# A change to a kernel

A Trainium2 kernel in Tile. Each change is traced through the code before it is run; then its result is given, and at the end why.

## The inputs

From the reference program:

~~~python
D_MODEL = 1024
BATCH = 1
SEQ = 256
DEPTH = 1
ATTN_HEADS = 8
ATTN_KV_HEADS = 2
ATTN_HEAD_DIM = 128
IDX_HEADS = 4
IDX_HEAD_DIM = 64
TOPK_MAX = 256
Q_BLOCK = 128
ROPE_THETA = 500000.0
ROPE_FRACTION = 4
SSD_EXPAND = 2
SSD_D_INNER = SSD_EXPAND * D_MODEL
SSD_HEAD_DIM = 64
SSD_HEADS = SSD_D_INNER // SSD_HEAD_DIM
SSD_GROUPS = 4
SSD_STATE = 128
SSD_CONV = 4
SSD_CHUNK = 128
SSD_CONV_CH = SSD_D_INNER + 2 * SSD_GROUPS * SSD_STATE
MEM_LEN = 256
MEM_HEADS = 4
MEM_HEAD_DIM = D_MODEL // MEM_HEADS
PEER_HEADS = 8
PEER_N_KEYS = 128
PEER_N_EXPERTS = PEER_N_KEYS * PEER_N_KEYS
PEER_KEY_DIM = 128
PEER_TOPK = 16
PEER_TOKEN_BLOCK = 128
N_BRANCHES = 2
EPS = 1e-6
IN_SPLIT_SIZES = (
    ATTN_HEADS * ATTN_HEAD_DIM,
    ATTN_KV_HEADS * ATTN_HEAD_DIM,
    ATTN_KV_HEADS * ATTN_HEAD_DIM,
    IDX_HEADS * IDX_HEAD_DIM,
    IDX_HEAD_DIM,
    IDX_HEADS,
    SSD_D_INNER,
    SSD_CONV_CH,
    SSD_HEADS,
    N_BRANCHES * D_MODEL,
)
GRID_W = 64
CTX_LEN = 256
def setup_inputs(seed=0):
    out = dict(first_inputs(seed))
    for name, value in second_inputs(seed + 1).items():
        if name != "x":
            out[name + "_2"] = value
    return out
def setup_inputs(seed=0):
    import zlib
    import numpy as np
    out = dict(_drawn_inputs(seed))
    spreads = {}
    factors = {'d_skip': 4.212,
     'ssd_norm_g': 3.249,
     'norm_cross_g': 7.531,
     'norm_mem_g': 6.914,
     'norm_ffn_g': 21.568,
     'norm_final_g': 7.733,
     'ctx_2': 47.303,
     'c_ctx_2': 30.348,
     'hg_norm_2': 11.442,
     'sgu_norm_g_2': 9.429,
     'sgu_norm_b_2': 50.197,
     'b_spatial_2': 10.561,
     'conv_b_2': 35.52,
     'norm_ffn_2': 5.251}
    for name, (base, spread) in spreads.items():
        noise = np.random.default_rng([zlib.crc32(name.encode()), seed]).standard_normal(out[name].shape)
        drawn = base * np.exp(spread * noise) if base else spread * noise
        out[name] = __import__('jax').numpy.asarray(drawn.astype(out[name].dtype))
    for name, factor in factors.items():
        out[name] = (out[name] * factor).astype(out[name].dtype)
    return out
~~~

## The kernel

This version passes the check below. Parts that the changes do not touch are left out, as marked.

~~~python
from contextlib import ExitStack
import concourse.bass as bass
import concourse.tile as tile
from concourse import mybir
from concourse._compat import with_exitstack
F32 = mybir.dt.float32
F32R = mybir.dt.float32r
BF = mybir.dt.bfloat16
I32 = mybir.dt.int32
U32 = mybir.dt.uint32
AF = mybir.ActivationFunctionType
ALU = mybir.AluOpType
AX = mybir.AxisListType
PSUM = bass.MemoryType.PSUM
EPS = 1e-6
# ... lines 16 to 18 left out
VEC = {}
_o = 0
for _n, _w in (
    ("norm_mix_g", 8), ("conv_w", 96), ("conv_b", 24), ("ssd_norm_g", 16), ("norm_cross_g", 8),
    ("norm_mem_g", 8), ("norm_ffn_g", 8), ("c_2", 8), ("c_ctx_2", 8), ("b_ada_2", 48),
    ("norm_mix_2", 8), ("norm_ffn_2", 8), ("hg_norm_2", 4), ("conv_w_2", 198), ("conv_b_2", 22),
    ("b_spatial_2", 4),
):
    VEC[_n] = (_o, _w)
    _o += _w
NVEC = _o
VEC_A = (0, VEC["norm_ffn_2"][0])
VEC_C = (VEC["norm_mix_2"][0], NVEC)
ROW = {}
_o = 0
for _n, _w in (
    ("dt_bias", 32), ("a_log", 32), ("d_skip", 32), ("inv", 24), ("norm_final_g", 1024),
    ("norm_final_2", 1024), ("sgu_norm_g_2", 512), ("sgu_norm_b_2", 512),
):
    ROW[_n] = (_o, _w)
    _o += _w
# ... lines 40 to 46 stand in the diff
    V, S, G, PE = nc.vector, nc.scalar, nc.gpsimd, nc.tensor
    KC = 8
    def dump(name, ap):
        if dbg is not None and name in dbg:
            if ap.dtype != dbg[name].dtype:
                ap = ap.bitcast(dbg[name].dtype)
            nc.sync.dma_start(dbg[name], ap)
    const = ctx.enter_context(tc.tile_pool(name="const", bufs=1))
# ... lines 55 to 67 stand in the diff
        return tmp[0].tile(list(shape), dt, name=name, tag=name, bufs=bufs)
    def PM(name="pm"):
        return mm.tile([128, 512], F32, name=name, tag="mm")
    def PT(name="pt"):
        return tp.tile([128, 512], F32, name=name, tag="tp")
    ident = const.tile([128, 128], F32, name="ident")
    nc.sync.dma_start(ident, I["ident"])
    nhalf = const.tile([128, 8], F32, name="nhalf")
    V.memset(nhalf, -0.5)
    env = {}
    def cs(o):
        return env["cst"][:, o:o + 128]
    def vc(n):
        o, w = VEC[n]
        return env["vec"][:, o - env["v0"]:o - env["v0"] + w]
    def load_consts(pool, rng):
        env["cst"] = pool.tile([128, NCST], F32, name="cst", tag="cst", bufs=1)
        env["vec"] = pool.tile([128, rng[1] - rng[0]], F32, name="vec", tag="vec", bufs=1)
        env["v0"] = rng[0]
        nc.sync.dma_start(env["vec"], I["vec"][:, rng[0]:rng[1]])
        nc.sync.dma_start(env["cst"], I["cst"])
    def row(n):
        o, w = ROW[n]
        return I["rows"][0:1, o:o + w].to_broadcast([128, w])
# ... lines 92 to 104 left out
    def raw_load(src, shape):
        r = stream.tile(list(shape), F32, name="raw", tag="raw", bufs=3)
        nc.sync.dma_start(r, src)
        return r
# ... lines 109 to 111 left out
        for kq in range(KQ):
# ... lines 113 to 116 left out
    def proj_t(wd, x, evac):
        n = wd.shape[3]
        pb = [PM(), PM()]
        for k, wh, wl, nk in wchunks(wd):
            hi, lo = x(k)
            for t in range(2):
                o = pb[t][:, 0:n]
                ts = slice(t * 128, t * 128 + 128)
                PE.matmul(o, hi[:, ts], wh, start=k == 0, stop=False)
                PE.matmul(o, hi[:, ts], wl, start=False, stop=False)
                PE.matmul(o, lo[:, ts], wh, start=False, stop=k == nk - 1)
        for t in range(2):
            evac(t, pb[t][:, 0:n])
    def mm_f(wd, x, pool):
        pb = [pool(), pool()]
        for k, wh, wl, nk in wchunks(wd):
            hi, lo = x(k)
            for b in range(4):
                o = pb[b // 2][:, (b % 2) * 256:(b % 2) * 256 + 256]
                ns = slice(b * 128, b * 128 + 128)
                PE.matmul(o, wh[:, ns], hi, start=k == 0 and b % 2 == 0, stop=False)
                PE.matmul(o, wh[:, ns], lo, start=False, stop=False)
                PE.matmul(o, wl[:, ns], hi, start=False, stop=k == nk - 1 and b % 2 == 1)
        return [q.rearrange("p (b t) -> p b t", b=2) for q in pb]
    def proj_f(wd, x, evac):
        for i, q in enumerate(mm_f(wd, x, PM)):
            evac(i, q)
# ... lines 144 to 150 stand in the diff
        for i, ps in enumerate(parts):
            for j, p in enumerate(ps):
# ... lines 153 to 164 stand in the diff
            t = PT()
            tv = t.rearrange("p (b t) -> p b t", b=2)
            for j in range(2):
                for tt in range(2):
                    PE.transpose(tv[:, j, tt * 128:tt * 128 + 128], src(tt, 2 * kp + j), ident)
            for j in range(2):
                k = 2 * kp + j
                g = gain(k) if gain is not None else None
                if g is None:
                    S.copy(hi(k), tv[:, j])
                    V.tensor_sub(lo(k), tv[:, j], hi(k))
                elif bias is None:
                    S.activation(hi(k), tv[:, j], AF.Identity, scale=g)
                    V.scalar_tensor_tensor(lo(k), tv[:, j], g, hi(k).bitcast(F32),
                                           op0=ALU.mult, op1=ALU.subtract)
                else:
                    y = T1()
                    V.tensor_scalar(y, tv[:, j], g, bias(k), op0=ALU.mult, op1=ALU.add)
                    S.copy(hi(k), y)
                    V.tensor_sub(lo(k), y, hi(k))
    def norm_fm(src, pool, tags, gain, bias=None, name=""):
        rs = rstd([[src[:, t]] for t in range(2)], 1024, name)
        xn = []
        for t in range(2):
            x = T4("xn")
            V.tensor_scalar(x, src[:, t], rs[:, t:t + 1], None, op0=ALU.mult)
            xn.append(x)
        hi = pool.tile([128, 8, 256], F32R, name=tags[0], tag=tags[0])
        lo = pool.tile([128, 8, 256], F32R, name=tags[1], tag=tags[1])
        to_fm(lambda tt, k: xn[tt][:, k * 128:k * 128 + 128], lambda k: hi[:, k], lambda k: lo[:, k],
              8, gain, bias)
        return hi, lo
    def softmax(lg, n, w, nm="sx"):
        mx = SM([128, n], nm + "m", bufs=3)
        sm = SM([128, n], nm + "s", bufs=3)
        V.tensor_reduce(mx, lg, axis=AX.X, op=ALU.max, negate=True)
        for i in range(n):
            S.activation(lg[:, i], lg[:, i], AF.Exp, bias=mx[:, i:i + 1], accum_out=sm[:, i:i + 1])
# ... lines 203 to 214 stand in the diff
        tmp[0] = pa.enter_context(tc.tile_pool(name="tA", bufs=2))
        A = pa.enter_context(tc.tile_pool(name="A", bufs=1))
        def B8(name, shape=(128, 8, 256), dt=F32):
            return A.tile(list(shape), dt, name=name, tag="b8", bufs=11)
        h = A.tile([128, 2, 1024], F32, name="h")
        xr = I["x"].rearrange("o (t p) d -> p (o t) d", p=128)
        for t in range(2):
            nc.sync.dma_start(h[:, t], xr[:, t])
        load_consts(A, VEC_A)
        rowA = A.tile([128, 120], F32, name="rowA")
        nc.sync.dma_start(rowA, I["rows"][0:1, 0:120].to_broadcast([128, 120]))
        posi = A.tile([128, 2], I32, name="posi")
        nc.sync.dma_start(posi, I["positions"].rearrange("o (t p) -> p (o t)", p=128),
                          allow_slow_non_contiguous=True)
        cmask = A.tile([128, 2, 256], F32, name="cmask")
        nc.sync.dma_start(cmask, I["cmask"])
        dtb, alog, dsk, inv = rowA[:, 0:32], rowA[:, 32:64], rowA[:, 64:96], rowA[:, 96:120]
        xt = norm_fm(h, xf, ("xhi", "xlo"), lambda k: vc("norm_mix_g")[:, k:k + 1])
        xa = pair(xt)
        dump("xhi", xt[0])
        posf = A.tile([128, 2], F32, name="posf")
        V.tensor_copy(posf, posi)
        ang = A.tile([128, 2, 24], F32, name="ang")
# ... lines 238 to 243 left out
        V.tensor_scalar(kk_, ang, 0.15915494309189535, magic, op0=ALU.mult, op1=ALU.add)
# ... lines 245 to 282 left out
        iw = A.tile([128, 2, 4], F32, name="iw")
# ... lines 284 to 319 left out
        for hp in range(4):
            kv = hp // 2
            pts = []
            for t in range(2):
# ... lines 324 to 331 left out
                V.scalar_tensor_tensor(lv, pv[:, :, 0:sw], 128.0 ** -0.5,
                                       msk[:, t, None, 0:sw].to_broadcast([128, 2, sw]),
                                       op0=ALU.mult, op1=ALU.add)
                softmax(lv, 2, sw)
                pt = PT()
                for j in range(2):
                    for s in range(t + 1):
                        c = (j * (t + 1) + s) * 128
                        PE.transpose(pt[:, c:c + 128], lv[:, j, s * 128:s * 128 + 128], ident)
                st = T2("pT")
                S.copy(st[:, 0:2 * sw], pt[:, 0:2 * sw])
                pts.append(st)
# ... lines 344 to 350 left out
                    PE.matmul(o[:, 128:256], vv(s), pts[1][:, c:c + 128], start=s == 0, stop=s == 1)
            ov = po.rearrange("p (b t) -> p b t", b=2)
            S.copy(ah[:, 2 * hp:2 * hp + 2], ov)
            V.tensor_sub(al[:, 2 * hp:2 * hp + 2], ov, ah[:, 2 * hp:2 * hp + 2])
        dump("ah", ah)
        if stop == "attn":
# ... lines 357 to 385 stand in the diff
        def conv_evac(g):
            dst = T4("cv").rearrange("p (b t) -> p b t", b=4) if g < 4 else bc[:, (g - 4) * 4:(g - 4) * 4 + 4]
            def f(i, p):
                for j in range(2):
                    b = g * 4 + i * 2 + j
                    o = dst[:, i * 2 + j]
                    S.activation(o, p[:, j], AF.Identity, scale=cw[:, b, 3:4], bias=cb[:, b:b + 1])
                    for w in range(3):
                        sh = 3 - w
                        V.scalar_tensor_tensor(o[:, sh:], p[:, j, 0:256 - sh], cw[:, b, w:w + 1], o[:, sh:],
# ... lines 396 to 402 stand in the diff
                        for j in range(4):
                            PE.transpose(q[:, j * 128:j * 128 + 128], dst[:, j, t * 128:t * 128 + 128], ident)
                        V.tensor_copy(xs[t][:, g * 512:g * 512 + 512], q)
                elif g == 4:
                    q = PT()
                    for j in range(4):
                        PE.transpose(q[:, j * 128:j * 128 + 128], dst[:, j, 0:128], ident)
                    V.tensor_copy(bmt, q)
            return f
        for g in (4, 5, 0, 1, 2, 3):
            proj_f(I["w_in"][3 + g], xa, conv_evac(g))
            ada()
        dump("xs0", xs[0])
        dump("bc", bc)
        dt = A.tile([128, 2, 32], F32, name="dt")
        adt = A.tile([128, 2, 32], F32, name="adt")
        eg = A.tile([128, 2, 32], F32, name="eg")
        ax = A.tile([128, 2, 32], F32, name="ax")
        za = A.tile([128, 2, 32], F32, name="za")
        zb = A.tile([128, 2, 32], F32, name="zb")
        def b2(a):
            return a[:, None, :].to_broadcast([128, 2, 32])
        V.tensor_tensor(dt, small[:, :, 324:356], b2(dtb), op=ALU.add)
        V.scalar_tensor_tensor(ax, dt, -1.0, dt, op0=ALU.mult, op1=ALU.max)
        S.activation(ax, ax, AF.Exp, scale=-1.0)
        V.tensor_scalar(za, ax, 2.0, None, op0=ALU.add)
        V.reciprocal(za, za)
        V.tensor_tensor(za, ax, za, op=ALU.mult)
        V.tensor_tensor(zb, za, za, op=ALU.mult)
# ... lines 432 to 435 left out
        V.tensor_tensor(ax, ax, za, op=ALU.mult)
        V.tensor_scalar(dt, dt, 0.0, None, op0=ALU.max)
        V.scalar_tensor_tensor(dt, ax, 2.0, dt, op0=ALU.mult, op1=ALU.add)
# ... lines 439 to 453 left out
        for c in range(2):
# ... lines 455 to 472 left out
            for g in range(4):
                u = T4("u").rearrange("p (h l) -> p h l", h=8)
                V.tensor_tensor(u, cs(C_LE)[:, None, :].to_broadcast([128, 8, 128]),
                                adt[:, c, g * 8:g * 8 + 8, None].to_broadcast([128, 8, 128]), op=ALU.mult)
                for hf in range(2):
                    q = PT()
                    uh = u[:, hf * 4:hf * 4 + 4]
                    PE.matmul(q, cs(C_GT), uh, start=True, stop=True)
                    S.activation(uh, q.rearrange("p (h l) -> p h l", h=4), AF.Exp)
                V.tensor_tensor(u, u, cbm[:, None, g * 128:g * 128 + 128].to_broadcast([128, 8, 128]), op=ALU.mult)
                y = PT()
                for j in range(8):
                    hh = g * 8 + j
                    PE.matmul(y[:, j * 64:j * 64 + 64], u[:, j], xd[:, hh * 64:hh * 64 + 64],
                              start=True, stop=True)
                xg = xs[c][:, g * 512:g * 512 + 512]
                V.tensor_tensor(xg, xg, y, op=ALU.add)
                if c == 1:
                    q = PT()
                    PE.matmul(q, bc[:, 4 + g, 128:256], st[:, g * 512:g * 512 + 512], start=True, stop=True)
                    yo = T2("yo")
                    V.tensor_tensor(xv(yo), xv(q), eg[:, 1, g * 8:g * 8 + 8, None].to_broadcast([128, 8, 64]),
                                    op=ALU.mult)
                    V.tensor_tensor(xg, xg, yo, op=ALU.add)
        dump("y1", xs[1])
        z = [B8(f"z{t}", (128, 2048)) for t in range(2)]
# ... lines 499 to 505 stand in the diff
            ada()
        mk = B8("mk")
        mv = B8("mv", (128, 2, 1024))
        with ExitStack() as pmem:
            mt = B8("mt", (128, 2, 1024))
            mr = I["mem"].rearrange("o (t p) d -> p (o t) d", p=128)
            nc.sync.dma_start(mt, mr)
            rs = rstd([[mt[:, t]] for t in range(2)], 1024, "mem")
            for t in range(2):
                V.tensor_scalar(mt[:, t], mt[:, t], rs[:, t:t + 1], None, op0=ALU.mult)
            mh, ml = B8("mh", dt=F32R), B8("ml", dt=F32R)
            to_fm(lambda tt, k: mt[:, tt, k * 128:k * 128 + 128], lambda k: mh[:, k], lambda k: ml[:, k], 8,
                  lambda k: vc("norm_mem_g")[:, k:k + 1])
            xm = pair((mh, ml))
# ... lines 520 to 525 stand in the diff
                ada()
        gc = A.tile([128, 8], F32, name="gc")
        V.scalar_tensor_tensor(gc, adaf[:, 8:16, 1], 1.0, vc("norm_mix_2"), op0=ALU.add, op1=ALU.mult)
        ct = B8("ct", (128, 2, 1024))
        nc.sync.dma_start(ct, I["ctx"].rearrange("o (t p) d -> p (o t) d", p=128))
        rs = rstd([[ct[:, t]] for t in range(2)], 1024, "ctx")
        for t in range(2):
            V.tensor_scalar(ct[:, t], ct[:, t], rs[:, t:t + 1], None, op0=ALU.mult)
# ... lines 534 to 565 stand in the diff
        yl = [B8(f"yl{i}", dt=F32R) for i in range(2)]
        to_fm(lambda tt, k: xs[tt][:, k * 128:k * 128 + 128], lambda k: yh[k // 8][:, k % 8],
              lambda k: yl[k // 8][:, k % 8], 16, lambda k: vc("ssd_norm_g")[:, k:k + 1])
        dump("yh0", yh[0])
# ... lines 570 to 586 stand in the diff
            g1 = T4("g1").rearrange("p (b t) -> p b t", b=4)
            proj_f(I["w_in"][15 + g], xa, lambda i, p: gate(i, p, g1))
            proj_f(I["w_ssd_branch"][g], lambda k: (yh[k // 8][:, k % 8], yl[k // 8][:, k % 8]),
                   lambda i, p: br1(i, p, g1))
        def add_h(g):
            def f(t, p):
                hs = h[:, t, g * 512:g * 512 + 512]
                V.tensor_tensor(hs, hs, p, op=ALU.add)
            return f
        for g in range(2):
            proj_t(I["w_out"][g], pair((gh, gl)), add_h(g))
        dump("h1", h)
        xt = norm_fm(h, xf, ("xhi", "xlo"), lambda k: vc("norm_cross_g")[:, k:k + 1])
        qx = B8("qx")
        for g in range(2):
            proj_f(I["w_cross_q"][g], pair(xt),
                   lambda i, p, g=g: S.copy(qx[:, g * 4 + i * 2:g * 4 + i * 2 + 2], p))
        oh, ol = B8("oh", dt=F32R), B8("ol", dt=F32R)
        for hh in range(4):
            pT = T4("pT").rearrange("p (m t) -> p m t", m=2)[:, :, 0:256]
            p = PT()
            pv = p.rearrange("p (t m) -> p t m", t=2)
            for t in range(2):
                for j in range(2):
                    PE.matmul(pv[:, t], qx[:, 2 * hh + j, t * 128:t * 128 + 128], mk[:, 2 * hh + j],
# ... lines 612 to 639 left out
    with ExitStack() as pp:
# ... lines 641 to 721 left out
                    cf_ = R.tile([128, 8, 16], BF, name="cf", bufs=1)
# ... lines 723 to 788 left out
        for n, bp in enumerate(order):
# ... lines 790 to 793 left out
            for i in range(2):
# ... lines 795 to 802 left out
                S.copy(ah_, w)
                V.tensor_sub(al_, w, ah_)
                st_, sp_ = n == 0 and i == 0, n == 63 and i == 1
                for hf in range(2):
                    vh, vl = split(r[:, i, hf * 512:hf * 512 + 512], [128, 512])
                    for t in range(2):
                        ts = slice(t * 128, t * 128 + 128)
                        o = yb[t * 2 + hf]
# ... lines 811 to 816 left out
    tmp[0] = ctx.enter_context(tc.tile_pool(name="tC", bufs=2))
    C = ctx.enter_context(tc.tile_pool(name="C", bufs=1))
    def K1(shape, name, bufs=1, dt=F32):
        return C.tile(list(shape), dt, name=name, tag=name, bufs=bufs)
    h0 = K1([128, 2, 512], "h0")
    nc.sync.dma_start(h0, h0d)
    dump("h0", h0)
    load_consts(C, VEC_C)
    x2 = K1([128, 2, 1024], "x2")
# ... lines 826 to 833 stand in the diff
        for hf in range(2):
            xs_ = x2[:, t, hf * 512:hf * 512 + 512]
            V.tensor_tensor(xs_, xs_, yb[t * 2 + hf], op=ALU.add)
    rs = rstd([[x2[:, t]] for t in range(2)], 1024, "fin")
    for t in range(2):
        V.scalar_tensor_tensor(x2[:, t], x2[:, t], rs[:, t:t + 1], nfg, op0=ALU.mult, op1=ALU.mult)
    dump("x2", x2)
    if stop == "B":
        return
    gm1 = K1([128, 8], "gm1")
# ... lines 844 to 976 stand in the diff
        def b4(a):
            return a[:, :, None].to_broadcast([128, 4, 128])
        mu = SM([128, 4], "mu")
        V.tensor_reduce(mu, wv, axis=AX.X, op=ALU.add)
        V.tensor_scalar(mu, mu, 1.0 / 128, None, op0=ALU.mult)
        V.tensor_tensor(wv, wv, b4(mu), op=ALU.subtract)
        q2 = T2("q2")
        V.tensor_tensor(q2, w, w, op=ALU.mult)
        r4 = SM([128, 4], "r4")
        V.tensor_reduce(r4, heads(q2), axis=AX.X, op=ALU.add)
        V.tensor_scalar(r4, r4, 1.0 / 128, EPS, op0=ALU.mult, op1=ALU.add)
        G.tensor_tensor(r4, r4, nhalf[:, 0:4], op=ALU.pow)
        V.tensor_tensor(wv, wv, b4(r4), op=ALU.mult)
        V.tensor_tensor(w, w, sgr[:, 0:512], op=ALU.mult)
        V.tensor_tensor(w, w, sgr[:, 512:1024], op=ALU.add)
        p = PT()
        for hh in range(4):
            hs = slice(hh * 128, hh * 128 + 128)
            PE.matmul(p[:, hs], ws[:, hh], vg[:, t, hs], start=True, stop=True)
        for hh in range(4):
# ... lines 997 to 1002 stand in the diff
    to_fm(lambda tt, k: mix[:, tt, k * 128:k * 128 + 128], lambda k: mh[:, k], lambda k: ml[:, k], 8,
          lambda k: vc("hg_norm_2")[:, k:k + 1] if k < 4 else None)
    def add_x2(t, g, p, gate):
        s_ = T2("gx")
        fs = slice(g * 512, g * 512 + 512)
        V.tensor_tensor(s_, p, gate[:, fs], op=ALU.mult)
        V.tensor_tensor(x2[:, t, fs], x2[:, t, fs], s_, op=ALU.add)
    for g in range(2):
        proj_t(I["w_out_2"][g], pair((mh, ml)), lambda t, p, g=g: add_x2(t, g, p, gb[0]))
# ... lines 1012 to 1014 left out
    xt = norm_fm(x2, xf, ("xhi", "xlo"), lambda k: gm2[:, k:k + 1], lambda k: adaf[:, 24 + k, 0:1])
    cw2, cb2 = vc("conv_w_2").rearrange("p (b w) -> p b w", w=9), vc("conv_b_2")
# ... lines 1017 to 1019 left out
    def up(g):
        wd = raw_load(I["w_down"][g], [128, 2, 1024])
        def f(i, p):
            b = 2 * g + i
            gs_ = K1([128, 256], "gs_", bufs=3)
            ac = K1([128, 256], "ac", bufs=3)
            S.copy(gs_, p[:, 1])
# ... lines 1027 to 1063 left out
        for hf in range(2):
            add_x2(t, hf, dn[t * 2 + hf], gb[1])
    rs = rstd([[x2[:, t]] for t in range(2)], 1024, "out")
# ... lines 1067 to 1073 left out
def layout(inputs):
# ... lines 1075 to 1084 left out
    for k in ("w_attn_branch", "w_ssd_branch", "w_out", "w_cross_q", "w_cross_kv", "w_cross_out", "w_peer_q",
              "w_ada_2", "w_in_2", "w_out_2"):
        r[k] = _blk(a[k][0])
    r["sub_keys"] = np.ascontiguousarray(a["peer_sub_keys"][0].transpose(3, 0, 1, 2).reshape(128, 2048))
    r["peer_u"] = np.ascontiguousarray(a["peer_u"][0].reshape(128, 64, 2, 8, 128).transpose(1, 4, 2, 3, 0))
    r["peer_v"] = np.ascontiguousarray(a["peer_v"][0].reshape(128, 64, 2, 1024).transpose(1, 0, 2, 3))
    wu = a["w_up_2"][0].reshape(1024, 2, 22, 128).transpose(0, 2, 1, 3).reshape(1024, 5632)
    r["w_up"] = _blk(wu)
    r["w_down"] = np.ascontiguousarray(a["w_down_2"][0].reshape(11, 2, 128, 1024).transpose(0, 2, 1, 3))
    r["w_spatial"] = np.ascontiguousarray(a["w_spatial_2"][0].transpose(2, 0, 1))
    r["ctx"] = np.ascontiguousarray(a["ctx_2"])
    def fm(v):
        return v.reshape(-1, 128).T
    parts = {k: fm(a[k].reshape(-1)) for k in VEC if k not in ("conv_w", "conv_w_2", "b_spatial_2")}
    parts["conv_w"] = a["conv_w"][0, :, 0].reshape(4, 24, 128).transpose(2, 1, 0).reshape(128, 96)
    parts["conv_w_2"] = a["conv_w_2"][0].reshape(9, 22, 128).transpose(2, 1, 0).reshape(128, 198)
    parts["b_spatial_2"] = a["b_spatial_2"][0].T
    r["vec"] = np.ascontiguousarray(np.concatenate([parts[k] for k in VEC], axis=1))
    inv = np.concatenate([np.float32(500000.0) ** (np.float32(-2.0) * np.arange(n, dtype=np.float32) / np.float32(2 * n))
                          for n in (16, 8)]).astype(np.float32)
    rows = {k: a[k].reshape(-1) for k in ROW if k != "inv"}
    rows["inv"] = inv
    r["rows"] = np.ascontiguousarray(np.concatenate([rows[k] for k in ROW])[None])
    i = np.arange(128)
    one = [i[:, None] > i, i[:, None] <= i, i[:, None] >= i, i[:, None] < i, np.ones((128, 128))]
# ... lines 1110 to 1125 stand in the diff
    return r
def kernel(**inputs):
    import numpy as _np
    import concourse.bacc as _bacc
    from concourse.bass_utils import run_bass_kernel_spmd as _run
    nc = _bacc.Bacc("TRN2", target_bir_lowering=False, num_devices=1)
    arrays = layout(inputs)
    aps = {n: nc.dram_tensor(n, a.shape, mybir.dt.from_np(a.dtype), kind="ExternalInput").ap()
# ... lines 1134 to 1139 left out
~~~

## The check

Each version is built for the chip and then run in the instruction-level simulator with its race detector on. The run must end, and the outputs must be finite and agree with the reference within bounds. A version can fail by a data race, a semaphore race, a deadlock, NaN or inf, wrong values, a read of memory that it has not written, or a refusal by the build. The simulator fills memory that was never written with NaN and refuses most reads of bytes that still belong to an earlier tile. Tile gives a tile its slot at its first write; tiles of one tag take their slots in the order in which the code first writes them, while other ready work may be reordered; a deadlock over slots is found when the kernel is built.

## Change 1, to the kernel above

~~~diff
--- before.py
+++ after.py
@@ -40,7 +40,7 @@
 NROW = _o
 C_GT, C_LE, C_GE, C_LT, C_ONE = (i * 128 for i in range(5))
 NCST = 5 * 128
-LEVELS = (64, 32, 16, 8, 4, 2, 1)
+LEVELS = (1, 2, 4, 8, 16, 32, 64)
 @with_exitstack
 def block_kernel(ctx, tc, I, out, dbg=None, stop=None):
     nc = tc.nc
@@ -55,13 +55,15 @@
     stream = ctx.enter_context(tc.tile_pool(name="stream", bufs=2))
     xf = ctx.enter_context(tc.tile_pool(name="xf", bufs=1))
     tmp = [None]
+    t2b = [5]
+    t4b = [3]
     mm = ctx.enter_context(tc.tile_pool(name="mm", bufs=4, space=PSUM))
     tp = ctx.enter_context(tc.tile_pool(name="tp", bufs=4, space=PSUM))
     dram = ctx.enter_context(tc.tile_pool(name="dram", bufs=1, space=bass.MemoryType.DRAM))
-    def T4(name="t4", dt=F32):
-        return tmp[0].tile([128, 1024], dt, name=name, tag="t4", bufs=2)
+    def T4(name="t4", dt=F32, shape=(128, 1024)):
+        return tmp[0].tile(list(shape), dt, name=name, tag="t4", bufs=t4b[0])
     def T2(name="t2", dt=F32, shape=(128, 512)):
-        return tmp[0].tile(list(shape), dt, name=name, tag="t2", bufs=3)
+        return tmp[0].tile(list(shape), dt, name=name, tag="t2", bufs=t2b[0])
     def T1(name="t1", dt=F32, shape=(128, 256)):
         return tmp[0].tile(list(shape), dt, name=name, tag="t1", bufs=3)
     def SM(shape, name, dt=F32, bufs=2):
@@ -144,7 +146,7 @@
     def pair(t):
         hi, lo = t
         return lambda k: (hi[:, k], lo[:, k])
-    def rstd(parts, width, name):
+    def rstd(parts, width, name, half=False):
         n = len(parts)
         m = len(parts[0])
         ss = SM([128, n, m], "ss" + name)
@@ -153,12 +155,15 @@
                 w = p.shape[1]
                 S.activation(T4("sq")[:, 0:w], p, AF.Square, accum_out=ss[:, i, j:j + 1])
         rs = SM([128, n], "rs" + name)
+        iw = (0.25 if half else 1.0) / width
         if m == 1:
-            V.tensor_scalar(rs, ss[:, :, 0], 1.0 / width, EPS, op0=ALU.mult, op1=ALU.add)
+            V.tensor_scalar(rs, ss[:, :, 0], iw, EPS, op0=ALU.mult, op1=ALU.add)
         else:
             V.tensor_add(rs, ss[:, :, 0], ss[:, :, 1])
-            V.tensor_scalar(rs, rs, 1.0 / width, EPS, op0=ALU.mult, op1=ALU.add)
+            V.tensor_scalar(rs, rs, iw, EPS, op0=ALU.mult, op1=ALU.add)
         G.tensor_tensor(rs, rs, nhalf[:, 0:n], op=ALU.pow)
+        if half:
+            V.tensor_scalar(rs, rs, 0.5, None, op0=ALU.mult)
         return rs
     def to_fm(src, hi, lo, nblk, gain=None, bias=None):
         for kp in range(nblk // 2):
@@ -203,12 +208,9 @@
         V.reciprocal(sm, sm)
         V.tensor_tensor(lg, lg, sm[:, :, None].to_broadcast([128, n, w]), op=ALU.mult)
     h0d = dram.tile([128, 2, 512], F32, name="h0d")
-    def log_sig(o, f):
-        u = T2("ls")
-        S.activation(u, f, AF.Abs)
-        S.activation(u, u, AF.Exp, scale=-1.0)
-        S.activation(u, u, AF.Ln, bias=1.0)
-        V.scalar_tensor_tensor(o, f, 0.0, u, op0=ALU.min, op1=ALU.subtract)
+    def silu2(o, x, th, xs=None):
+        S.activation(th, x, AF.Tanh, scale=0.5)
+        V.scalar_tensor_tensor(o, th, 1.0, x if xs is None else xs, op0=ALU.add, op1=ALU.mult)
     adaf = const.tile([128, 48, 2], F32, name="adaf")
     hd = dram.tile([128, 2, 1024], F32, name="hd")
     with ExitStack() as pa:
@@ -357,29 +359,35 @@
             return
         cs2 = A.tile([128, 8, 32], F32, name="cs2")
         V.memset(cs2, 0.0)
-        S.activation(cs2[:, :, 0], vc("c_2"), AF.Silu)
-        S.activation(cs2[:, :, 1], vc("c_ctx_2"), AF.Silu)
-        ada_g = [0]
+        ct2 = A.tile([128, 16], F32, name="ct2")
+        cc = env["vec"][:, VEC["c_2"][0]:VEC["c_2"][0] + 16]
+        silu2(ct2, cc, ct2)
+        V.tensor_scalar(cs2[:, :, 0:2], ct2.rearrange("p (c k) -> p k c", c=2), 0.5, None, op0=ALU.mult)
+        ada_st = [0, None]
         def ada():
-            g = ada_g[0]
-            if g == 12:
-                return
-            ada_g[0] += 1
-            p = PT()
-            for kq in range(2):
-                r = raw_load(I["w_ada_2"][g, kq], [128, 4, 512])
-                for j in range(4):
-                    PE.matmul(p[32 * j:32 * j + 32, :], cs2[:, kq * 4 + j], r[:, j], start=kq == 0, stop=kq == 1,
-                              tile_position=(0, 32 * j))
-            ar = T2("ar")
-            S.copy(ar, p)
-            q = PT()
-            for b in range(4):
-                PE.transpose(q[:, b * 128:b * 128 + 128], ar[:, b * 128:b * 128 + 128], ident)
-            ab = adaf[:, g * 4:g * 4 + 4]
-            V.tensor_reduce(ab, q.rearrange("p (b j c) -> p b c j", b=4, c=32)[:, :, 0:2], axis=AX.X, op=ALU.add)
-            V.tensor_tensor(ab, ab, vc("b_ada_2")[:, g * 4:g * 4 + 4, None].to_broadcast([128, 4, 2]), op=ALU.add)
+            g, prev = ada_st
+            if g < 12:
+                p = PT()
+                for kq in range(2):
+                    r = raw_load(I["w_ada_2"][g, kq], [128, 4, 512])
+                    for j in range(4):
+                        PE.matmul(p[32 * j:32 * j + 32, :], cs2[:, kq * 4 + j], r[:, j], start=kq == 0, stop=kq == 1,
+                                  tile_position=(0, 32 * j))
+                ar = T2("ar")
+                S.copy(ar, p)
+                ada_st[0], ada_st[1] = g + 1, ar
+            else:
+                ada_st[1] = None
+            if prev is not None:
+                q = PT()
+                for b in range(4):
+                    PE.transpose(q[:, b * 128:b * 128 + 128], prev[:, b * 128:b * 128 + 128], ident)
+                ab = adaf[:, g * 4 - 4:g * 4]
+                V.tensor_reduce(ab, q.rearrange("p (b j c) -> p b c j", b=4, c=32)[:, :, 0:2], axis=AX.X, op=ALU.add)
+                V.tensor_tensor(ab, ab, vc("b_ada_2")[:, g * 4 - 4:g * 4, None].to_broadcast([128, 4, 2]), op=ALU.add)
         cw, cb = vc("conv_w").rearrange("p (b w) -> p b w", w=4), vc("conv_b")
+        cwb = env["vec"][:, VEC["conv_w"][0]:VEC["conv_w"][0] + 120]
+        V.tensor_scalar(cwb, cwb, 0.5, None, op0=ALU.mult)
         bc = B8("bc")
         xs = [B8(f"xs{t}", (128, 2048)) for t in range(2)]
         bmt = A.tile([128, 512], F32, name="bmt")
@@ -396,7 +404,9 @@
                                                op0=ALU.mult, op1=ALU.add)
                 if i == 0:
                     return
-                S.activation(dst, dst, AF.Silu)
+                th = T4("th").rearrange("p (b t) -> p b t", b=4)
+                S.activation(th, dst, AF.Tanh)
+                V.scalar_tensor_tensor(dst, th, 1.0, dst, op0=ALU.add, op1=ALU.mult)
                 if g < 4:
                     for t in range(2):
                         q = PT()
@@ -499,7 +509,7 @@
         for g in range(4):
             def zf(t, p, g=g):
                 zs = z[t][:, g * 512:g * 512 + 512]
-                S.activation(zs, p, AF.Silu)
+                silu2(zs, p, zs)
                 xg = xs[t][:, g * 512:g * 512 + 512]
                 V.tensor_tensor(xg, xg, zs, op=ALU.mult)
             proj_t(I["w_in"][9 + g], xa, zf)
@@ -520,6 +530,7 @@
             for g in range(2):
                 proj_f(I["w_cross_kv"][g], xm,
                        lambda i, p, g=g: S.copy(mk[:, g * 4 + i * 2:g * 4 + i * 2 + 2], p))
+                ada()
             for g in range(2):
                 proj_t(I["w_cross_kv"][2 + g], xm,
                        lambda t, p, g=g: S.copy(mv[:, t, g * 512:g * 512 + 512], p))
@@ -534,32 +545,43 @@
         ch, cl = B8("ch", dt=F32R), B8("cl", dt=F32R)
         to_fm(lambda tt, k: ct[:, tt, k * 128:k * 128 + 128], lambda k: ch[:, k], lambda k: cl[:, k], 8,
               lambda k: gc[:, k:k + 1], lambda k: adaf[:, k, 1:2])
-        cg, ck, cv = B8("cg", (128, 4, 512)), B8("ck", (128, 4, 512)), B8("cv8", (128, 2, 512))
+        cv = B8("cv8", (128, 2, 512))
+        zer = A.tile([128, 256], BF, name="zer")
+        V.memset(zer, 0.0)
+        ckt = B8("ckt", (128, 4, 512))
         for d in range(2):
-            def cf(t, p, d=d):
-                log_sig(cg[:, d * 2 + t], p)
-                S.activation(ck[:, d * 2 + t], p, AF.Sigmoid, scale=-1.0)
-            proj_t(I["w_in_2"][d], pair((ch, cl)), cf)
+            ck = T4("ck", shape=(128, 4, 256))
+            cd = T4("cd", shape=(128, 4, 256))
+            V.memset(cd[:, :, 0:1] if d else cd[:, :, 255:256], 1.0)
+            def cf(i, p, d=d, ck=ck, cd=cd):
+                th = T2("cth", shape=(128, 2, 256))
+                S.activation(th, p, AF.Tanh, scale=0.5)
+                hs = slice(i * 2, i * 2 + 2)
+                V.tensor_scalar(ck[:, hs], th, -0.5, 0.5, op0=ALU.mult, op1=ALU.add)
+                dst, src = (cd[:, hs, 1:256], th[:, :, 0:255]) if d else (cd[:, hs, 0:255], th[:, :, 1:256])
+                V.tensor_scalar(dst, src, 0.5, 0.5, op0=ALU.mult, op1=ALU.add)
+            proj_f(I["w_in_2"][d], pair((ch, cl)), cf)
+            for hh in range(4):
+                ch_ = cd[:, hh] if d else cd[:, hh, ::-1]
+                V.tensor_tensor_scan(ch_, ch_, zer, 1.0, ALU.mult, ALU.add)
+            V.tensor_tensor(ck, ck, cd, op=ALU.mult)
+            for t in range(2):
+                q = PT()
+                for hh in range(4):
+                    PE.transpose(q[:, hh * 128:hh * 128 + 128], ck[:, hh, t * 128:t * 128 + 128], ident)
+                S.copy(ckt[:, d * 2 + t], q)
         proj_t(I["w_in_2"][2], pair((ch, cl)), lambda t, p: S.copy(cv[:, t], p))
         for d in range(2):
-            for t in range(2):
-                p = PT()
-                PE.matmul(p, cs(C_LT if d else C_GT), cg[:, d * 2 + t], start=True, stop=t != d)
-                if t == d:
-                    PE.matmul(p, cs(C_ONE), cg[:, d * 2 + 1 - t], start=False, stop=True)
-                e = T2("ce")
-                S.activation(e, p, AF.Exp)
-                V.tensor_tensor(ck[:, d * 2 + t], ck[:, d * 2 + t], e, op=ALU.mult)
             p = PT()
             for hh in range(4):
                 hs = slice(hh * 128, hh * 128 + 128)
                 for t in range(2):
-                    PE.matmul(p[:, hs], ck[:, d * 2 + t, hs], cv[:, t, hs], start=t == 0, stop=t == 1)
+                    PE.matmul(p[:, hs], ckt[:, d * 2 + t, hs], cv[:, t, hs], start=t == 0, stop=t == 1)
             hc = T2("hc")
             S.copy(hc, p)
             nc.sync.dma_start(h0d[:, d], hc)
         dump("adaf", adaf)
-        rs = rstd([[xs[t][:, 0:1024], xs[t][:, 1024:2048]] for t in range(2)], 2048, "ssd")
+        rs = rstd([[xs[t][:, 0:1024], xs[t][:, 1024:2048]] for t in range(2)], 2048, "ssd", half=True)
         for t in range(2):
             V.tensor_scalar(xs[t], xs[t], rs[:, t:t + 1], None, op0=ALU.mult)
         yh = [B8(f"yh{i}", dt=F32R) for i in range(2)]
@@ -570,17 +592,17 @@
         gm, gh, gl = B8("gm"), B8("gh", dt=F32R), B8("gl", dt=F32R)
         for g in range(2):
             def gate(i, p, dst):
-                S.activation(dst[:, i * 2:i * 2 + 2], p, AF.Sigmoid)
+                S.activation(dst[:, i * 2:i * 2 + 2], p, AF.Tanh, scale=0.5)
             def br0(i, p, gt):
                 o = gm[:, g * 4 + i * 2:g * 4 + i * 2 + 2]
-                V.tensor_tensor(o, p, gt[:, i * 2:i * 2 + 2], op=ALU.mult)
+                V.scalar_tensor_tensor(o, gt[:, i * 2:i * 2 + 2], 1.0, p, op0=ALU.add, op1=ALU.mult)
             def br1(i, p, gt):
                 sl = slice(g * 4 + i * 2, g * 4 + i * 2 + 2)
                 t = gt[:, i * 2:i * 2 + 2]
-                V.tensor_tensor(t, p, t, op=ALU.mult)
+                V.scalar_tensor_tensor(t, t, 1.0, p, op0=ALU.add, op1=ALU.mult)
                 V.tensor_tensor(gm[:, sl], gm[:, sl], t, op=ALU.add)
-                S.copy(gh[:, sl], gm[:, sl])
-                V.tensor_sub(gl[:, sl], gm[:, sl], gh[:, sl])
+                S.mul(gh[:, sl], gm[:, sl], 0.5)
+                V.scalar_tensor_tensor(gl[:, sl], gm[:, sl], 0.5, gh[:, sl].bitcast(F32), op0=ALU.mult, op1=ALU.subtract)
             g0 = T4("g0").rearrange("p (b t) -> p b t", b=4)
             proj_f(I["w_in"][13 + g], xa, lambda i, p: gate(i, p, g0))
             proj_f(I["w_attn_branch"][g], pair((ah, al)), lambda i, p: br0(i, p, g0))
@@ -826,8 +848,6 @@
     nc.sync.dma_start(x2, hd)
     nfg = K1([128, 1024], "nfg")
     nc.sync.dma_start(nfg, row("norm_final_g"))
-    gla = K1([128, 7, 2, 128], "gla")
-    nc.sync.dma_start(gla, I["gla"])
     lmask = K1([128, 7, 128], "lmask", dt=I32)
     nc.sync.dma_start(lmask, I["lmask"])
     for t in range(2):
@@ -844,133 +864,82 @@
     gm2 = K1([128, 8], "gm2")
     V.scalar_tensor_tensor(gm1, adaf[:, 8:16, 0], 1.0, vc("norm_mix_2"), op0=ALU.add, op1=ALU.mult)
     V.scalar_tensor_tensor(gm2, adaf[:, 32:40, 0], 1.0, vc("norm_ffn_2"), op0=ALU.add, op1=ALU.mult)
-    gb = [K1([128, 1024], "g1b"), K1([128, 1024], "g2b")]
-    for w in range(2):
-        for hf in range(2):
-            p = PT()
-            for j in range(4):
-                dg = T1("dg")
-                V.tensor_scalar(dg[:, 0:128], ident, adaf[:, 16 + 24 * w + hf * 4 + j, 0:1], None, op0=ALU.mult)
-                PE.matmul(p[:, j * 128:j * 128 + 128], cs(C_ONE), dg[:, 0:128], start=True, stop=True)
-            S.copy(gb[w][:, hf * 512:hf * 512 + 512], p)
     xt = norm_fm(x2, xf, ("xhi", "xlo"), lambda k: gm1[:, k:k + 1], lambda k: adaf[:, k, 0:1])
     xa = pair(xt)
-    gF = [K1([128, 2, 512], f"gF{d}") for d in range(2)]
-    kF = [K1([128, 2, 4, 128], f"kF{d}") for d in range(2)]
-    vt = K1([128, 2, 512], "vt")
-    qF = K1([128, 2, 4, 128], "qF")
-    for d in range(2):
-        def fe(t, p, d=d):
-            f = T2("f")
-            S.copy(f, p)
-            log_sig(gF[d][:, t], f)
-            q = PT()
-            for j in range(4):
-                PE.transpose(q[:, j * 128:j * 128 + 128], f[:, j * 128:j * 128 + 128], ident)
-            S.activation(kF[d][:, t], q.rearrange("p (h t) -> p h t", h=4), AF.Sigmoid, scale=-1.0)
-        proj_t(I["w_in_2"][d], xa, fe)
-    def qe(i, p):
-        for t in range(2):
-            o = qF[:, t, i * 2:i * 2 + 2]
-            S.activation(o, p[:, :, t * 128:t * 128 + 128], AF.Silu)
-            V.tensor_scalar(o, o, 128.0 ** -0.5, None, op0=ALU.mult)
-    proj_f(I["w_in_2"][3], xa, qe)
-    proj_t(I["w_in_2"][2], xa, lambda t, p: S.copy(vt[:, t], p))
-    Ss = K1([128, 2, 4, 128], "Ss")
-    E6 = K1([128, 6, 4, 128], "E6")
-    def heads(a):
-        return a.rearrange("p (h t) -> p h t", h=4)
-    for t in range(2):
-        kd = T2("kd")
-        V.tensor_tensor(heads(kd), kF[0][:, t], kF[1][:, t], op=ALU.add)
-        p = PT()
-        for hh in range(4):
-            hs = slice(hh * 128, hh * 128 + 128)
-            PE.matmul(p[:, hs], kd[:, hs], qF[:, t, hh], start=True, stop=True)
-        S.copy(Ss[:, t], heads(p))
-        for li, L in enumerate(LEVELS):
-            pf, pb = PT(), PT()
-            for d, pq in ((0, pf), (1, pb)):
-                for hh in range(4):
-                    hs = slice(hh * 128, hh * 128 + 128)
-                    PE.matmul(pq[:, hs], gF[d][:, t, hs], gla[:, li, d], start=True, stop=True)
-            def half(a, w):
-                return a.rearrange("p (n w l) -> p n w l", w=2, l=L)[:, :, w]
-            def fl(a):
-                return a.rearrange("p h t -> p (h t)")
-            kl, ql = T2("kl"), T2("ql")
-            S.activation(half(kl, 0), half(pf, 0), AF.Exp)
-            S.activation(half(ql, 1), half(pf, 1), AF.Exp)
-            S.activation(half(kl, 1), half(pb, 1), AF.Exp)
-            S.activation(half(ql, 0), half(pb, 0), AF.Exp)
-            for w in range(2):
-                V.tensor_tensor(half(kl, w), half(kl, w), half(fl(kF[w][:, t]), w), op=ALU.mult)
-            V.tensor_tensor(ql, ql, fl(qF[:, t]), op=ALU.mult)
-            p = PT()
-            for hh in range(4):
-                hs = slice(hh * 128, hh * 128 + 128)
-                PE.matmul(p[:, hs], kl[:, hs], ql[:, hs], start=True, stop=True)
-            V.copy_predicated(Ss[:, t], lmask[:, li, None, :].to_broadcast([128, 4, 128]), heads(p))
-    et = K1([128, 2, 4], "et")
-    hx = K1([128, 2, 4, 128], "hx")
-    plan = ((0, 0, C_LE, qF), (0, 0, C_GT, kF[0]), (1, 0, C_GE, qF), (0, 1, C_LE, qF), (1, 1, C_LT, kF[1]), (1, 1, C_GE, qF))
-    for i, (d, t, m, mul) in enumerate(plan):
-        p = PT()
-        for hh in range(4):
-            hs = slice(hh * 128, hh * 128 + 128)
-            PE.matmul(p[:, hs], gF[d][:, t, hs], cs(m), start=True, stop=True)
-        S.activation(E6[:, i], heads(p), AF.Exp)
-        if i == 0:
-            V.tensor_copy(et[:, 0], E6[:, i, :, 127])
-        if i == 5:
-            V.tensor_copy(et[:, 1], E6[:, i, :, 0])
-        V.tensor_tensor(E6[:, i], E6[:, i], mul[:, t], op=ALU.mult)
-    for d in range(2):
-        V.tensor_tensor(hx[:, d], heads(h0[:, d]), et[:, d, :, None].to_broadcast([128, 4, 128]), op=ALU.mult)
-    sx = []
-    for kq_, qq_ in ((1, 3), (4, 2)):
-        p = PT()
-        for hh in range(4):
-            PE.matmul(p[:, hh * 128:hh * 128 + 128], E6[:, kq_, hh], E6[:, qq_, hh], start=True, stop=True)
-        s_ = K1([128, 4, 128], f"sx{kq_}")
-        S.copy(s_, heads(p))
-        sx.append(s_)
-    h0v = [heads(h0[:, d]) for d in range(2)]
-    mix = K1([128, 2, 1024], "mix")
-    for t in range(2):
-        p = PT()
-        for hh in range(4):
-            hs = slice(hh * 128, hh * 128 + 128)
-            if t == 0:
-                terms = ((Ss[:, 0, hh], vt[:, 0, hs]), (sx[1][:, hh], vt[:, 1, hs]), (E6[:, 0, hh], h0v[0][:, hh]),
-                         (E6[:, 2, hh], hx[:, 1, hh]))
-            else:
-                terms = ((Ss[:, 1, hh], vt[:, 1, hs]), (sx[0][:, hh], vt[:, 0, hs]), (E6[:, 3, hh], hx[:, 0, hh]),
-                         (E6[:, 5, hh], h0v[1][:, hh]))
-            for i, (a, b) in enumerate(terms):
-                PE.matmul(p[:, hs], a, b, start=i == 0, stop=i == 3)
-        o = mix[:, t, 0:512]
-        S.copy(o, p)
-        q2 = T2("q2")
-        V.tensor_tensor(q2, o, o, op=ALU.mult)
-        r4 = SM([128, 4], "r4")
-        V.tensor_reduce(r4, heads(q2), axis=AX.X, op=ALU.add)
-        V.tensor_scalar(r4, r4, 1.0 / 128, EPS, op0=ALU.mult, op1=ALU.add)
-        G.tensor_tensor(r4, r4, nhalf[:, 0:4], op=ALU.pow)
-        V.tensor_tensor(heads(o), heads(o), r4[:, :, None].to_broadcast([128, 4, 128]), op=ALU.mult)
-    def ge(t, p):
-        s_ = T2("sg")
-        S.activation(s_, p, AF.Silu)
-        V.tensor_tensor(mix[:, t, 0:512], mix[:, t, 0:512], s_, op=ALU.mult)
-    proj_t(I["w_in_2"][4], xa, ge)
     ws = K1([128, 4, 128], "ws")
     nc.sync.dma_start(ws, I["w_spatial"])
     sgr = K1([128, 1024], "sgr")
     nc.sync.dma_start(sgr, I["rows"][0:1, ROW["sgu_norm_g_2"][0]:ROW["sgu_norm_g_2"][0] + 1024].to_broadcast([128, 1024]))
     ut = K1([128, 2, 512], "ut")
     vg = K1([128, 2, 512], "vg")
+    kF = [K1([128, 2, 4, 128], f"kF{d}") for d in range(2)]
+    vt = K1([128, 2, 512], "vt")
+    qF = K1([128, 2, 4, 128], "qF")
+    Pf, Sf, Pb, Sb = (K1([128, 2, 4, 128], n_) for n_ in ("Pf", "Sf", "Pb", "Sb"))
+    V.memset(Sf, 1.0)
+    V.memset(Pb, 1.0)
+    def heads(a):
+        return a.rearrange("p (h t) -> p h t", h=4)
+    def flat(a):
+        return a.rearrange("p t h k -> p (t h k)")
+    def hview(a, i):
+        return a.rearrange("p t h k -> p h t k")[:, 2 * i:2 * i + 2]
+    def tview(a):
+        return a.rearrange("p h (t k) -> p h t k", t=2)
+    for d in range(2):
+        def fe(i, p, d=d):
+            th = T2("th", shape=(128, 2, 256))
+            S.activation(th, p, AF.Tanh, scale=0.5)
+            V.tensor_scalar(hview((Pf, Sb)[d], i), tview(th), 0.5, 0.5, op0=ALU.mult, op1=ALU.add)
+            V.tensor_scalar(hview(kF[d], i), tview(th), -0.5, 0.5, op0=ALU.mult, op1=ALU.add)
+        proj_f(I["w_in_2"][d], xa, fe)
+    def qe(i, p):
+        th = T2("th", shape=(128, 2, 256))
+        silu2(th, p, th)
+        V.tensor_scalar(hview(qF, i), tview(th), 0.5 * 128.0 ** -0.5, None, op0=ALU.mult)
+    proj_f(I["w_in_2"][3], xa, qe)
+    Ss = K1([128, 2, 4, 128], "Ss")
+    def scores(kl, ql, t):
+        p = PT()
+        for hh in range(4):
+            PE.matmul(p[:, hh * 128:hh * 128 + 128], kl[:, t, hh], ql[:, t, hh], start=True, stop=True)
+        return heads(p)
+    SH = [128, 2, 4, 128]
+    kd = K1(SH, "kl", bufs=2)
+    V.tensor_tensor(kd, kF[0], kF[1], op=ALU.add)
+    for t in range(2):
+        S.copy(Ss[:, t], scores(kd, qF, t))
+    for li, L in enumerate(LEVELS):
+        def half(a, w, L=L):
+            return flat(a).rearrange("p (n w l) -> p n w l", w=2, l=L)[:, :, w]
+        def tot(a, w, j, L=L):
+            return half(a, w)[:, :, j:j + 1].to_broadcast([128, 512 // L, L])
+        kl, ql = K1(SH, "kl", bufs=2), K1(SH, "ql", bufs=2)
+        for o, w, a, b in ((kl, 0, kF[0], Sf), (kl, 1, kF[1], Pb), (ql, 0, qF, Sb), (ql, 1, qF, Pf)):
+            V.tensor_tensor(half(o, w), half(a, w), half(b, w), op=ALU.mult)
+        for a, w, b, w2, j in ((Sf, 0, Pf, 1, L - 1), (Pf, 1, Pf, 0, L - 1), (Pb, 1, Sb, 0, 0), (Sb, 0, Sb, 1, 0)):
+            V.tensor_tensor(half(a, w), half(a, w), tot(b, w2, j), op=ALU.mult)
+        for t in range(2):
+            V.copy_predicated(Ss[:, t], lmask[:, li, None, :].to_broadcast([128, 4, 128]), scores(kl, ql, t))
+    hx = K1([128, 2, 4, 128], "hx")
+    V.tensor_tensor(hx[:, 0], heads(h0[:, 0]), Pf[:, 0, :, 127:128].to_broadcast([128, 4, 128]), op=ALU.mult)
+    V.tensor_tensor(hx[:, 1], heads(h0[:, 1]), Sb[:, 1, :, 0:1].to_broadcast([128, 4, 128]), op=ALU.mult)
+    V.tensor_tensor(Sf[:, 0], Sf[:, 0], kF[0][:, 0], op=ALU.mult)
+    V.tensor_tensor(Pb[:, 1], Pb[:, 1], kF[1][:, 1], op=ALU.mult)
+    V.tensor_tensor(Pf, Pf, qF, op=ALU.mult)
+    V.tensor_tensor(Sb, Sb, qF, op=ALU.mult)
+    sx = []
+    for ka, kt, qa in ((Sf, 0, Pf), (Pb, 1, Sb)):
+        p = PT()
+        for hh in range(4):
+            PE.matmul(p[:, hh * 128:hh * 128 + 128], ka[:, kt, hh], qa[:, 1 - kt, hh], start=True, stop=True)
+        s_ = K1([128, 4, 128], f"sx{kt}")
+        S.copy(s_, heads(p))
+        sx.append(s_)
+    proj_t(I["w_in_2"][6], xa, lambda t, p: S.activation(vg[:, t], p, AF.Gelu))
+    proj_t(I["w_in_2"][2], xa, lambda t, p: S.copy(vt[:, t], p))
     proj_t(I["w_in_2"][5], xa, lambda t, p: S.activation(ut[:, t], p, AF.Gelu))
-    proj_t(I["w_in_2"][6], xa, lambda t, p: S.activation(vg[:, t], p, AF.Gelu))
+    mix = K1([128, 2, 1024], "mix")
     for t in range(2):
         w = vg[:, t]
         wv = heads(w)
@@ -997,6 +966,43 @@
             hs = slice(hh * 128, hh * 128 + 128)
             V.scalar_tensor_tensor(mix[:, t, 512 + hh * 128:640 + hh * 128], p[:, hs],
                                    vc("b_spatial_2")[:, hh:hh + 1], ut[:, t, hs], op0=ALU.add, op1=ALU.mult)
+    h0v = [heads(h0[:, d]) for d in range(2)]
+    for t in range(2):
+        p = PT()
+        for hh in range(4):
+            hs = slice(hh * 128, hh * 128 + 128)
+            if t == 0:
+                terms = ((Ss[:, 0, hh], vt[:, 0, hs]), (sx[1][:, hh], vt[:, 1, hs]), (Pf[:, 0, hh], h0v[0][:, hh]),
+                         (Sb[:, 0, hh], hx[:, 1, hh]))
+            else:
+                terms = ((Ss[:, 1, hh], vt[:, 1, hs]), (sx[0][:, hh], vt[:, 0, hs]), (Pf[:, 1, hh], hx[:, 0, hh]),
+                         (Sb[:, 1, hh], h0v[1][:, hh]))
+            for i, (a, b) in enumerate(terms):
+                PE.matmul(p[:, hs], a, b, start=i == 0, stop=i == 3)
+        o = mix[:, t, 0:512]
+        S.copy(o, p)
+        q2 = T2("q2")
+        V.tensor_tensor(q2, o, o, op=ALU.mult)
+        r4 = SM([128, 4], "r4")
+        V.tensor_reduce(r4, heads(q2), axis=AX.X, op=ALU.add)
+        V.tensor_scalar(r4, r4, 1.0 / 128, EPS, op0=ALU.mult, op1=ALU.add)
+        G.tensor_tensor(r4, r4, nhalf[:, 0:4], op=ALU.pow)
+        V.tensor_scalar(r4, r4, 0.5, None, op0=ALU.mult)
+        V.tensor_tensor(heads(o), heads(o), r4[:, :, None].to_broadcast([128, 4, 128]), op=ALU.mult)
+    def ge(t, p):
+        s_ = T2("sg")
+        silu2(s_, p, s_)
+        V.tensor_tensor(mix[:, t, 0:512], mix[:, t, 0:512], s_, op=ALU.mult)
+    proj_t(I["w_in_2"][4], xa, ge)
+    gb = [K1([128, 1024], "g1b"), K1([128, 1024], "g2b")]
+    for w in range(2):
+        for hf in range(2):
+            p = PT()
+            for j in range(4):
+                dg = T1("dg")
+                V.tensor_scalar(dg[:, 0:128], ident, adaf[:, 16 + 24 * w + hf * 4 + j, 0:1], None, op0=ALU.mult)
+                PE.matmul(p[:, j * 128:j * 128 + 128], cs(C_ONE), dg[:, 0:128], start=True, stop=True)
+            S.copy(gb[w][:, hf * 512:hf * 512 + 512], p)
     dump("mix", mix)
     mh = xf.tile([128, 8, 256], F32R, name="mixh", tag="xhi")
     ml = xf.tile([128, 8, 256], F32R, name="mixl", tag="xlo")
@@ -1110,16 +1116,10 @@
     r["ident"] = np.eye(128, dtype=np.float32)
     r["iota"] = np.ascontiguousarray(np.broadcast_to(i, (128, 128)).astype(np.float32))
     r["cst"] = np.ascontiguousarray(np.concatenate(one, axis=1).astype(np.float32))
-    gla, lm = [], []
+    lm = []
     for L in LEVELS:
         blk, lft = i // (2 * L), i % (2 * L) < L
-        mid = blk * 2 * L + L
-        tau = i[:, None]
-        lf = lft[None]
-        gla.append([np.where(lf, (tau > i) & (tau < mid), (tau >= mid) & (tau <= i)),
-                    np.where(lf, (tau >= i) & (tau < mid), (tau >= mid) & (tau < i))])
         lm.append((blk[:, None] == blk) & (lft[:, None] != lft))
-    r["gla"] = np.ascontiguousarray(np.array(gla).transpose(2, 0, 1, 3).astype(np.float32))
     r["lmask"] = np.ascontiguousarray(np.array(lm).transpose(1, 0, 2).astype(np.int32))
     t = np.arange(256).reshape(2, 128).T
     r["cmask"] = np.where(np.arange(256)[None, None, :] <= t[:, :, None], 0.0, NEG).astype(np.float32)
~~~

### Trace

1. The hunks, in the diff's order:
   - `LEVELS` is reversed.
   - Tags t4 and t2 go from 2 and 3 slots to 3 and 5.
   - `rstd` gains `half`.
   - `log_sig` becomes `silu2`.
   - `ada` is split over two calls, with `ct2`, `cs2` and an in-place halving of the conv weights.
   - The conv evacuation, `zf` and the gates use Tanh.
   - One more `ada()` site appears, in the cross_kv loop.
   - The context state is built feature-major with a scan (`zer`, `ckt`, `ck`, `cd`).
   - The `gla` input goes on both sides.
   - The second block's mixer uses the running products `Pf, Sf, Pb, Sb`.
   - The order of the gated mix, the gelu part and `gb` changes.

2. Does the reversed `LEVELS` separate masks from levels? `layout` builds `lm` with `for L in LEVELS`, and the kernel enumerates the same tuple for `lmask[:, li]`. The indices stay paired. Each mask is symmetric in its two axes and the masks are disjoint, so the order of `copy_predicated` does not change the result.

3. Constants. `cc` takes 16 columns from `c_2`; `c_2` and `c_ctx_2` are adjacent with 8 each. `ct2.rearrange("p (c k) -> p k c", c=2)` is [128,8,2], the shape of `cs2[:, :, 0:2]`. `silu2` writes tanh(x/2), then (th+1)·x; the 0.5 that follows gives silu. `cwb` spans 120 = 96+24 columns, conv_w then conv_b. Its in-place write precedes the conv reads in program order, and Tile tracks that dependence. The conv result c/2 goes through Tanh and (th+1)·c/2 = silu(c).

4. Does `ada` finish all 12 groups? Call 1: g=0, prev None, writes `ar` 0. Call 2: g=1, writes `ar` 1 and stores columns 0:4 from `ar` 0. Call 12: g=11, stores 40:44. Call 13: g=12 takes the else branch, but `prev` was unpacked earlier, so 44:48 is stored. The printed call sites give 6 (conv) + 4 (z) + 2 (new) + 2 = 14 calls. Call 14 has prev None and does nothing. `gc` reads `adaf` only after that, so every column is written.

5. Can the held `ar` block tag t2? The sixth call's `ar` lives through the SSD loop, which writes `yo` for c=1, until the seventh call. One slot of 5 is held and 4 remain for work that ran in 3. The transpose that frees it depends on nothing that waits for its slot. At the 13th call it is consumed while tA is still current.

6. Tag t4: in conv, `dst` and `th` are live together, which needs 2 of 3. In the context loop each d holds `ck` and `cd`; d=1's second tile waits on d=0's readers, all of which precede it. `cd` is first written by its memset, before `ck`, and neither order blocks the other.

7. Factor of two in SSD: `zf` forms zs = 2·silu, so xs is doubled. `half=True` uses 0.25/2048 with unchanged EPS, then pow −0.5, then ×0.5. The product with doubled xs equals the old value. `nhalf[:, 0:n]` is −0.5 as before. The gates: `br0` and `br1` give 2·sigmoid·p, their sum sits in `gm`, and `S.mul` by 0.5 with the matching 0.5 in `gl` restores it. Each `scalar_tensor_tensor` has at most one PSUM tensor input, which the Trainium skill's PSUM page allows and two of which it forbids.

8. Context scan. Old d=0: C_GT sums tau>t over tile 0 plus all of tile 1, an exclusive suffix. New: cd[t] = sig(t+1) for t=0..254, cd[255]=1, scanned through `::-1`. At t=255 the scan gives 1, at 254 sig(255), at 0 the product of 1..255. This agrees. d=1 puts 1 in column 0 and sig(t−1) elsewhere: an exclusive prefix, as C_LT gave. The recurrence is prev·x + 0 with `zer` memset first. Input and output coincide element by element, with no shifted overlap. Both SBUF inputs start at partition 0, so the two-quadrant hang does not arise.

9. `ck` is feature-major [128,4,256]. The transpose of `ck[:, hh, t*128...]` puts time on partitions and feature at hh·128, which is the old token-major layout. `ckt` is 4·512·4 = 8192 bytes, one b8 slot, and it replaces `cg`/`ck`, so fewer b8 slots are live. The product with `cv` is unchanged.

10. Mixer, L=1: Pf=Sig, Sf=1, Pb=1, Sb=Sig. The old left mask for forward keys is tau>i, tau<mid, which is Sf; right queries are Pf; left backward queries are Sb; right backward keys are Pb. The four products match. Updates: Sf left multiplies Pf right's last element before Pf right is changed; Pb right multiplies Sb left's first before Sb left is changed. The in-place `Pf,1` reads `Pf,0` and `Sb,0` reads `Sb,1`, which are disjoint. For L=2, n=256 and the shape is [128,256,2]. At L=64, n=8 and `tot` is [128,8,64]; the result covers 128 positions, never crossing a (t,h) row, since 2L=128 divides it.

11. After the levels, `hx` reads Pf[:,0,:,127] and Sb[:,1,:,0] before either is multiplied by qF. These equal the old `et`. Then Sf0·kF0, Pb1·kF1, Pf·qF and Sb·qF replace E6 entries 1, 4, {0,3} and {2,5}. `sx` pairs (Sf0,Pf1) and (Pb1,Sb0); the final terms match the old table. qF gets 0.5·128^−0.5 on 2·silu. r4 is halved and `ge` multiplies by 2·silu, so the scale closes.

12. Moved names: `vg`, `vt`, `ut`, `ws` and `sgr` are written before use; `heads` precedes `scores`; `h0v` is defined before its loop. The gelu half fills mix 512:1024 first and the later loop 0:512, both before `to_fm`. `gb` is filled before `add_x2` runs. The xhi slot is rewritten after `ge`, its last reader, and Tile waits on that.

13. Space: each tmp pool grows by 4+4 KiB. In C, `gla` 7, `gF` 8 and `E6` 12 KiB go, and four products of 4 KiB plus two `kl` and two `ql` of 4 KiB come, for +5 KiB net (less a few bytes). C therefore grows by about 13 KiB. The printed C tiles, tC, xf and raw slots come to about 185 KiB of roughly 208. Lines with other stream, C and PEER tiles are left out, so the total cannot be formed.

14. The algebra, first-write order and slots all close. The riskiest new access is the in-place reversed scan on `cd`, closed by the memset of its end column and the shift by one. What remains is unseen space in the PEER and C phases and the builder's acceptance of the scan operands. The forecast is a pass.

Verdict before the run: it passes the check (chance of passing: 77 in 100).

### Result

The version passed the check.

## Why change 1 passed

A near version read memory that it had not written, or went out of bounds:

~~~text
RuntimeError: Attempt to read data for sbuf tensor adaf_77 (id: 8) accessed memory that's uninitialized
~~~

From that version to this one:

~~~diff
--- before.py
+++ after.py
@@ -531,4 +531,5 @@
                 proj_f(I["w_cross_kv"][g], xm,
                        lambda i, p, g=g: S.copy(mk[:, g * 4 + i * 2:g * 4 + i * 2 + 2], p))
+                ada()
             for g in range(2):
                 proj_t(I["w_cross_kv"][2 + g], xm,
~~~

The passing kernel had 12 `ada()` calls for 12 groups, and each call finished its own group. The change makes `ada` lag by one. A call writes `ar` for group g and stores `adaf[:, g * 4 - 4:g * 4]` from the `ar` of the call before. Twelve groups therefore need 13 calls.

The printed sites without the added line give 6 (conv) + 4 (`zf` loop) + 2 (second `w_cross_kv` loop) = 12. The last store is then `adaf` 40:44, and 44:48 is never written.

Those columns are read by the `gb` loop: with `w` = 1 and `hf` = 1, `16 + 24 * w + hf * 4 + j` is 44 to 47. The near version lacks only the added `ada()`, and its message, a read of uninitialized memory in `adaf_77`, fits this. It names the tensor, not the columns or the reader; by the count above only 44:48 stay unwritten, and in the printed code only the `gb` loop computes with them.

With the added line there are 14 calls. Call 13 finds g = 12, has already unpacked `prev`, and stores 44:48. Call 14 has `prev` None and does nothing.

The call count comes from the code; the rule that unwritten memory may as a rule not be read comes from the check and the message.

The trace in hindsight. The forecast was right. Step 4 decided it: it counted 6 + 4 + 2 + 2 = 14 calls, found that call 13 stores 44:48 and that call 14 is harmless, and set the stores before the reads. It did not work out that 12 calls would leave 44:48 unwritten. Step 14 ranked the reversed scan as the riskiest access, while the near version broke on `adaf`. Step 13 rested on left-out tiles, as it said; the pass settles that the space fits and that the builder and simulator accept the scan operands. Neither is shown on a chip: not run.

To carry over. When a helper called once per group is changed to finish the previous call's group, count its calls over all sites: n groups need n + 1 calls, and the last group's columns must be stored before they are read.
